# A change to a kernel

A Trainium2 kernel in Tile. Each change is traced through the code before it is run; then its result is given, and at the end why.

## The inputs

From the reference program:

~~~python
D_MODEL = 1024
BATCH = 1
SEQ = 256
DEPTH = 1
MEM_LEN = 256
HEAD_DIM = 64
LRU_WIDTH = D_MODEL // 2
LRU_BLOCKS = 8
LRU_BLOCK_W = LRU_WIDTH // LRU_BLOCKS
CONV_W = 4
LRU_C = 8.0
MOBA_HEADS = 4
MOBA_WIDTH = MOBA_HEADS * HEAD_DIM
MOBA_BLOCK = 256
MOBA_TOPK = 3
Q_CHUNK = 128
MEM_HEADS = 4
MEM_WIDTH = MEM_HEADS * HEAD_DIM
MIX_WIDTH = LRU_WIDTH + MOBA_WIDTH + MEM_WIDTH
IN_WIDTH = 2 * LRU_WIDTH + 3 * MOBA_WIDTH + MEM_WIDTH
D_FF = ((8 * D_MODEL // 3 + 127) // 128) * 128
NORM_EPS = 1e-6
kernel_name = "hymba_rglru_moba_memxattn_macaron"
_drawn_inputs = setup_inputs
def setup_inputs(seed: int = 0) -> dict:
    key = jax.random.key(seed)
    ks = jax.random.split(key, 24)
    def normal(k, shape, scale):
        return jax.random.normal(k, shape, jnp.float32) * scale
    def gain(k, n):
        return 1.0 + 0.02 * jax.random.normal(k, (DEPTH, n), jnp.float32)
    u = jax.random.uniform(ks[12], (DEPTH, LRU_WIDTH), jnp.float32, minval=0.9, maxval=0.999)
    a0 = u ** (1.0 / LRU_C)
    lam = jnp.log(a0) - jnp.log1p(-a0)
    return {
        "x": normal(ks[0], (BATCH, SEQ, D_MODEL), 1.0),
        "mem": normal(ks[1], (BATCH, MEM_LEN, D_MODEL), 1.0),
        "ffn1_norm": gain(ks[2], D_MODEL),
        "ffn1_w_in": normal(ks[3], (DEPTH, D_MODEL, 2 * D_FF), D_MODEL ** -0.5),
        "ffn1_w_out": normal(ks[4], (DEPTH, D_FF, D_MODEL), D_FF ** -0.5),
        "mix_norm": gain(ks[5], D_MODEL),
        "mem_norm": gain(ks[6], D_MODEL),
        "w_in": normal(ks[7], (DEPTH, D_MODEL, IN_WIDTH), D_MODEL ** -0.5),
        "lru_conv_w": normal(ks[8], (DEPTH, CONV_W, LRU_WIDTH), CONV_W ** -0.5),
        "lru_conv_b": normal(ks[9], (DEPTH, LRU_WIDTH), 0.01),
        "lru_a_w": normal(ks[10], (DEPTH, LRU_BLOCKS, LRU_BLOCK_W, LRU_BLOCK_W), LRU_BLOCK_W ** -0.5),
        "lru_a_b": normal(ks[11], (DEPTH, LRU_BLOCKS, LRU_BLOCK_W), 0.01),
        "lru_x_w": normal(ks[13], (DEPTH, LRU_BLOCKS, LRU_BLOCK_W, LRU_BLOCK_W), LRU_BLOCK_W ** -0.5),
        "lru_x_b": normal(ks[14], (DEPTH, LRU_BLOCKS, LRU_BLOCK_W), 0.01),
        "lru_lambda": lam,
        "moba_q_norm": gain(ks[15], HEAD_DIM),
        "moba_k_norm": gain(ks[16], HEAD_DIM),
        "mem_w_kv": normal(ks[17], (DEPTH, D_MODEL, 2 * MEM_WIDTH), D_MODEL ** -0.5),
        "mem_q_norm": gain(ks[18], HEAD_DIM),
        "mem_k_norm": gain(ks[19], HEAD_DIM),
        "w_out": normal(ks[20], (DEPTH, MIX_WIDTH, D_MODEL), MIX_WIDTH ** -0.5),
        "ffn2_norm": gain(ks[21], D_MODEL),
        "ffn2_w_in": normal(ks[22], (DEPTH, D_MODEL, 2 * D_FF), D_MODEL ** -0.5),
        "ffn2_w_out": normal(ks[23], (DEPTH, D_FF, D_MODEL), D_FF ** -0.5),
    }
def setup_inputs(seed=0):
    import zlib
    import numpy as np
    out = dict(_drawn_inputs(seed))
    spreads = {}
    factors = {'ffn1_norm': 6.277,
     'mix_norm': 6.405,
     'mem_norm': 8.0,
     'lru_conv_b': 9.424,
     'lru_a_b': 64.0,
     'lru_x_b': 55.219,
     'moba_q_norm': 8.0,
     'moba_k_norm': 8.0,
     'mem_q_norm': 8.0,
     'mem_k_norm': 8.0,
     'ffn2_norm': 21.656}
    for name, (base, spread) in spreads.items():
        noise = np.random.default_rng([zlib.crc32(name.encode()), seed]).standard_normal(out[name].shape)
        drawn = base * np.exp(spread * noise) if base else spread * noise
        out[name] = __import__('jax').numpy.asarray(drawn.astype(out[name].dtype))
    for name, factor in factors.items():
        out[name] = (out[name] * factor).astype(out[name].dtype)
    return out
~~~

## The kernel

This version passes the check below. Parts that the changes do not touch are left out, as marked.

~~~python
from contextlib import ExitStack, contextmanager
import concourse.bass as bass
import concourse.tile as tile
from concourse import mybir
from concourse._compat import with_exitstack
from concourse.masks import make_identity
F32 = mybir.dt.float32
F32R = mybir.dt.float32r
I32 = mybir.dt.int32
AF = mybir.ActivationFunctionType
OP = mybir.AluOpType
AX = mybir.AxisListType
P = 128
D = 1024
SEQ = 256
NT = SEQ // P
KT = D // P
DFF = 2816
FC = 256
NFC = DFF // FC
HD = 64
NH = 4
LRU = 512
CT = LRU // P
EPS = 1e-6
NEG = -1e30
RAW_BUFS = 3
HOOKS = (0, 6, 9)
# ... lines 29 to 41 stand in the diff
@with_exitstack
def hymba_layer(ctx, tc, x, mem, ffn1_norm, ffn1_w_in, ffn1_w_out, mix_norm, mem_norm, w_in,
                lru_conv_w, lru_conv_b, lru_a_w, lru_a_b, lru_x_w, lru_x_b, lru_lambda,
                moba_q_norm, moba_k_norm, mem_w_kv, mem_q_norm, mem_k_norm, w_out,
                ffn2_norm, ffn2_w_in, ffn2_w_out, out):
    nc = tc.nc
    pool = lambda name, bufs=1, **kw: ctx.enter_context(tc.tile_pool(name=name, bufs=bufs, **kw))
    cst = pool("cst")
# ... lines 50 to 53 left out
    hlp = pool("hl", HL_BUFS)
# ... lines 55 to 57 left out
    big = pool("big", 6)
    ps_h = pool("ps_h", 2, space=bass.MemoryType.PSUM)
    ps_t = pool("ps_t", 2, space=bass.MemoryType.PSUM)
    ps_o = pool("ps_o", 4, space=bass.MemoryType.PSUM)
    mm = nc.tensor.matmul
# ... lines 63 to 65 left out
    @contextmanager
    def in_order():
        traced = nc.cur_bb.bb.instructions
        at = len(traced)
        yield
        last = {}
        for i in traced[at:]:
            if i.engine in last:
                tc.add_manual_dep(i, last[i.engine], mybir.DependencyInfo(
                    mybir.DependencyClass.NoSync, mybir.DependencyReason.DATA), reason="in_order")
            last[i.engine] = i.name
    now, marks, tasks = [0], {}, []
    def at(name, fn, *args):
        tasks.append((marks["kv"] + PLAN[name], fn, args))
    def run_tasks():
        while due := [t for t in tasks if t[0] <= now[0]]:
# ... lines 82 to 90 stand in the diff
            self.tiles, self.loads, self.raw = tiles, loads, None
        def load(self, part=None):
            if self.raw is None:
                self.raw = rawp.tile([P, 2048], F32, name="raw")
                self.todo = self.loads(self.raw)
            n = len(self.todo) if part is None else part
            for dst, src in self.todo[:n]:
                nc.sync.dma_start(dst, src)
            self.todo = self.todo[n:]
        def halve(self, i, ways=1, pool_ways=()):
            raw = self.raw[:, i * 1024:(i + 1) * 1024]
            hi = hlp.tile([P, 1024], F32R, name="whi")
            lo = hlp.tile([P, 1024], F32R, name="wlo")
            for w in range(ways):
                s = slice(w * 1024 // ways, (w + 1) * 1024 // ways)
                nc.scalar.activation(hi[:, s], raw[:, s], AF.Copy)
                sub = nc.gpsimd.tensor_sub if w in pool_ways else nc.vector.tensor_sub
                sub(lo[:, s], raw[:, s], hi[:, s].bitcast(F32))
                k = self.tiles // 2
                yield hi.rearrange("p (k n) -> p k n", k=k), lo.rearrange("p (k n) -> p k n", k=k)
    def finish(steps):
        for u in steps:
            pass
        return u
    def in_unit(w, c0s, width, k0, single=False):
        wv = w[0].rearrange("(k p) n -> p k n", p=P)
        def loads(raw):
# ... lines 118 to 121 left out
            return [(v[:, :, s], wv[:, k0:k0 + 4, c0:c0 + width]) for s, c0 in enumerate(c0s)]
# ... lines 123 to 126 left out
    def split(dh, dl, src):
        nc.scalar.activation(dh, src, AF.Copy)
        nc.vector.tensor_sub(dl, src, dh.bitcast(F32))
    def rsqrt(ss, n, count, out):
        v = sm.tile([P, n], F32, name="var", tag="var")
        nc.gpsimd.tensor_scalar(v, ss, 1.0 / count, EPS, op0=OP.mult, op1=OP.add)
        nc.gpsimd.tensor_tensor(out, v, mhalf[:, :n], op=OP.pow)
    def row_scale(a, name):
        scr = cm.tile([P, D], mybir.dt.bfloat16, name="scr", tag="scr", bufs=1)
        ss = sm.tile([P, 1], F32, name="ss", tag="ss")
        nc.scalar.activation(scr, a, AF.Square, accum_out=ss)
        keep = sm.tile([P, 1], F32, name=name, tag="keep", bufs=16)
        rsqrt(ss, 1, D, keep)
        return keep
    def transposed(a, g, t, pre, src_pool=None):
        return finish(transposed_steps(a, g, t, pre, src_pool))
    def transposed_steps(a, g, t, pre, src_pool=None):
        pl = src_pool or xtp
        h = pl.tile([P, KT, P], F32R, name=f"{pre}h{t}", tag=f"xh{t}" if src_pool is None else "big")
        l = pl.tile([P, KT, P], F32R, name=f"{pre}l{t}", tag=f"xl{t}" if src_pool is None else "big")
        ps, ss = [], []
        for b in range(2):
            p = ps_t.tile([P, 4, P], F32, name="tp", tag="tp")
            ps.append(p)
            for k in range(4):
                nc.tensor.transpose(p[:, k, :], a[:, (4 * b + k) * P:(4 * b + k + 1) * P], ident)
            yield h, l
        for b in range(2):
            s = cm.tile([P, 4, P], F32, name="xg", tag="xg")
            ss.append(s)
            nc.vector.tensor_mul(s, ps[b], g[:, 4 * b:4 * b + 4, None].to_broadcast([P, 4, P]))
            yield h, l
        for b in range(2):
            nc.scalar.activation(h[:, 4 * b:4 * b + 4, :], ss[b], AF.Copy)
            yield h, l
        for b in range(2):
            ks = slice(4 * b, 4 * b + 4)
            nc.vector.tensor_sub(l[:, ks, :], ss[b], h[:, ks, :].bitcast(F32))
            yield h, l
    stream = []
    def project(units, xT, use, wide=False):
        hs = {}
        high, low = ((0, 0),), ((0, 1), (1, 0))
        def part(q):
            def go(u, ts=range(NT), parts=high + low):
                for t in ts:
                    if t not in hs:
                        hs[t] = (ps_o if wide else ps_h).tile([P, 512], F32, name="h", tag="o" if wide else "h")
                    x = xT()[t]
                    for k in range(2):
# ... lines 177 to 185 stand in the diff
    def ffn(xT, rs, w1, w2, first, done, hooks={}):
        st = {}
        def begin():
            st["cx"] = ExitStack()
            st["ff"] = st["cx"].enter_context(tc.tile_pool(name="ff", bufs=2))
            st["rh"], st["rr"] = [], []
            for t in range(NT):
                a = sm.tile([P, 1], F32, name="rh", tag="keep", bufs=16)
                nc.vector.tensor_scalar(a, rs[t], 0.5, None, op0=OP.mult)
                b = sm.tile([P, 1], F32, name="rr", tag="keep", bufs=16)
                nc.vector.tensor_mul(b, a, rs[t])
                st["rh"].append(a)
                st["rr"].append(b)
            st["o"] = [[None, None], [None, None]]
        def use(c):
            def go(t, h):
                if c == 0 and t == 0:
                    begin()
                ff = st["ff"]
                th = ff.tile([P, FC], F32, name="th", tag="th")
                nc.scalar.activation(th, h[:, :FC], AF.Tanh, scale=st["rh"][t])
                s1 = ff.tile([P, FC], F32, name="s1", tag="s1")
                nc.vector.scalar_tensor_tensor(s1, th, 1.0, h[:, :FC], op0=OP.add, op1=OP.mult)
                g = ff.tile([P, FC], F32, name="g", tag="g", bufs=3)
                nc.vector.scalar_tensor_tensor(g, h[:, FC:], st["rr"][t], s1, op0=OP.mult, op1=OP.mult)
                st["g", c, t] = g
                if c == 0 and t == 1:
                    turn(0)
            return go
        def turn(c):
            ff = st["ff"]
            p = ps_t.tile([P, 2, NT, P], F32, name="tp", tag="tp")
            for t in range(NT):
                for k in range(2):
                    nc.tensor.transpose(p[:, k, t, :], st["g", c, t][:, k * P:(k + 1) * P], ident)
            gh = ff.tile([P, 2, NT, P], F32R, name="gh", tag="gh")
            gl = ff.tile([P, 2, NT, P], F32R, name="gl", tag="gl")
            split(gh, gl, p)
            st["gT", c] = gh, gl
        def rows(c, k, t, hfs, u):
            gh, gl = st["gT", c]
            for hf in hfs:
                if c == k == 0:
                    st["o"][t][hf] = ps_o.tile([P, 512], F32, name="o", tag="o")
            for g, parts in ((gh, (0, 1)), (gl, (0,))):
                for hf in hfs:
                    for j in parts:
                        mm(st["o"][t][hf], lhsT=g[:, k, t, :], rhs=u[j][:, 0, hf * 512:(hf + 1) * 512],
                           start=c == k == 0 and g is gh and j == 0, stop=c == NFC - 1 and k == 1 and g is gl)
        def second(c, k):
            def go(u):
                if c < NFC - 1:
                    for t in range(NT):
                        rows(c, k, t, (0, 1), u)
                    if k == (c < NFC - 2):
                        turn(c + 1)
                    if k == 1:
                        hooks.get(c, lambda: None)()
                elif k == 0:
                    st["u"] = u
                else:
                    for t in range(NT):
                        for hf in range(2):
                            rows(c, 0, t, (hf,), st["u"])
                            rows(c, 1, t, (hf,), u)
                        done(t, st["o"][t])
                    st["cx"].close()
            return go
        for c in range(NFC):
            units = [in_unit(w1, (c * FC, DFF + c * FC), FC, k0, first and c == 0) for k0 in (0, 4)]
            project(units, xT, use(c), c == 1)
# ... lines 257 to 261 left out
    ident = cst.tile([P, P], F32, name="ident")
# ... lines 263 to 273 left out
        p = ps_t.tile([P, n], F32, name="tp", tag="tp")
# ... lines 275 to 278 left out
    cols = {}
# ... lines 280 to 285 left out
    def parameters():
# ... lines 287 to 296 left out
        rows = cst.tile([n, P], F32, name="prm")
        at = 0
        for name, src, k in srcs:
# ... lines 300 to 309 left out
        for name, w in (("wa", lru_a_w), ("wx", lru_x_w)):
            wt = cst.tile([P, CT, P], F32, name=name)
            nc.gpsimd.memset(wt, 0.0)
            for i in range(2):
                nc.sync.dma_start(wt[i * HD:(i + 1) * HD, :, i * HD:(i + 1) * HD],
                                    w[0].rearrange("(c s) i o -> s i c o", s=2)[i])
            cols[name] = wt
        for name in ("ba", "bx"):
            h = cst.tile([P, CT], F32, name=name + "h")
            nc.vector.tensor_scalar(h, cols[name], 0.5, None, op0=OP.mult)
            cols[name + "h"] = h
        h = cst.tile([P, CT], F32, name="ban")
        nc.vector.tensor_scalar(h, cols["ba"], -1.0, None, op0=OP.mult)
        cols["ban"] = h
        for name, q, k in (("gb", "nq", "nk"), ("gc", "nmq", "nmk")):
            h = cst.tile([P, 1], F32, name=name)
            nc.vector.scalar_tensor_tensor(h, cols[q], 0.125, cols[k], op0=OP.mult, op1=OP.mult)
            cols[name] = h
        lam = cols["lam"]
        t0 = cst.tile([P, CT], F32, name="sp0")
        nc.scalar.activation(t0, lam, AF.Abs)
        e0 = cst.tile([P, CT], F32, name="sp1")
        nc.scalar.activation(e0, t0, AF.Exp, scale=-1.0)
        d0 = cst.tile([P, CT], F32, name="sp2")
        nc.vector.tensor_scalar(d0, e0, 2.0, None, op0=OP.add)
        nc.vector.reciprocal(d0, d0)
        y0 = cst.tile([P, CT], F32, name="sp3")
        nc.vector.tensor_mul(y0, e0, d0)
        y2 = cst.tile([P, CT], F32, name="sp4")
        nc.vector.tensor_mul(y2, y0, y0)
        acc = cst.tile([P, CT], F32, name="sp5")
        nc.vector.tensor_scalar(acc, y2, 1.0 / 17, None, op0=OP.mult)
        for m in (15, 13, 11, 9, 7, 5, 3):
            nc.vector.scalar_tensor_tensor(acc, acc, 1.0 / m, y2, op0=OP.add, op1=OP.mult)
        nc.vector.scalar_tensor_tensor(acc, acc, 1.0, y0, op0=OP.add, op1=OP.mult)
        nl = cst.tile([P, CT], F32, name="sp6")
        nc.vector.tensor_scalar(nl, lam, -1.0, 0.0, op0=OP.mult, op1=OP.max)
        sp2 = cst.tile([P, CT], F32, name="sp7")
        nc.vector.scalar_tensor_tensor(sp2, acc, 2.0, nl, op0=OP.mult, op1=OP.add)
        spm4 = cst.tile([P, CT], F32, name="sp8")
        nc.vector.tensor_scalar(spm4, sp2, -4.0, None, op0=OP.mult)
        nc.vector.tensor_scalar(sp2, sp2, 2.0, None, op0=OP.mult)
        cols["sp2"], cols["spm4"] = sp2, spm4
        dist = cm.tile([P, P], F32, name="dist", tag="xg")
        nc.gpsimd.iota(dist, pattern=[[-1, P]], base=0, channel_multiplier=1, allow_small_or_imprecise_dtypes=True)
        b_diag = cst.tile([P, NH, P], F32, name="b_diag")
        b_low = cst.tile([P, NH, P], F32, name="b_low")
        for i, h in enumerate(ORDER):
            slope = 2.0 ** (-8.0 * (h + 1) / NH)
            nc.gpsimd.tensor_scalar(b_low[:, i, :], dist, -slope, -slope * P, op0=OP.mult, op1=OP.add)
            nc.gpsimd.tensor_scalar(b_diag[:, i, :], dist, -slope, None, op0=OP.mult)
            nc.gpsimd.affine_select(out=b_diag[:, i, :], in_=b_diag[:, i, :], compare_op=OP.is_ge, fill=NEG,
                                    base=0, pattern=[[-1, P]], channel_multiplier=1)
        cols["b_diag"], cols["b_low"] = b_diag, b_low
    x1, xT1, r2 = [None, None], [None, None], [None, None]
    def after1(t, o):
        x1[t] = resp.tile([P, D], F32, name=f"xb{t}", tag="res")
        for hf in range(2):
            cs = slice(hf * 512, (hf + 1) * 512)
            nc.vector.scalar_tensor_tensor(x1[t][:, cs], o[hf], 0.5, xs[t][:, cs], op0=OP.mult, op1=OP.add)
        xT1[t] = transposed(x1[t], cols["g2"], t, "b")
        r2[t] = row_scale(x1[t], f"r2_{t}")
    mT, rm = [None, None], [None, None]
    def memory(t):
        a = resp.tile([P, D], F32, name=f"mem{t}", tag="res")
        nc.sync.dma_start(a, mem2d[t * P:(t + 1) * P, :])
        mT[t] = transposed(a, cols["gm"], t, "m", big)
        rm[t] = row_scale(a, f"rm_{t}")
    ffn(lambda: xT, r1, ffn1_w_in, ffn1_w_out, True, after1,
        {HOOKS[0]: lambda: later(parameters), HOOKS[1]: lambda: later(memory, 0), HOOKS[2]: lambda: later(memory, 1)})
    mix = ExitStack()
    L = {}
    def heads_T(name, src, n, dsts):
        wk = L["wk"]
# ... lines 384 to 403 stand in the diff
        return e
    def evac_heads(h, r, name, t):
        e = L["wk"].tile([P, 2 * NH, HD + 1], F32, name=f"{name}{t}", tag=name, bufs=2)
        nc.gpsimd.memset(e[:, :, HD:], 1.0)
        nc.scalar.activation(e[:, :, :HD], h.rearrange("p (h d) -> p h d", d=HD), AF.Copy, scale=r)
        return e
    def use_kv(t, h):
        if t == 0:
            L["wk"] = mix.enter_context(tc.tile_pool(name="mx", bufs=2))
            L["mkT"] = L["wk"].tile([P, 2, SEQ], F32, name="mkT", tag="mkT", bufs=1)
            L["mv"] = []
        e = evac_heads(h, rm[t], "mkv", t)
        at(f"mk{t}", heads_T, f"mk{t}", e[:, :NH, :HD], NH, [(L["mkT"][:, :, t * P:(t + 1) * P], None)])
        L["mv"].append(e[:, NH:, :])
    marks["kv"] = len(stream)
    project([in_unit(mem_w_kv, (0,), 512, k0) for k0 in (0, 4)], lambda: mT, use_kv, wide=False)
    def mix_in(c0, use):
        project([in_unit(w_in, (c0,), 512, k0) for k0 in (0, 4)], lambda: xT1, use)
    def use_x(t, h):
        if t == 0:
            xc = L["xc"] = xcp.tile([P, CT, 3 + SEQ], F32, name="xc")
            nc.gpsimd.memset(xc[:, :, 0:3], 0.0)
# ... lines 426 to 475 stand in the diff
        for c in range(CT):
# ... lines 477 to 561 stand in the diff
                rs = sm.tile([P, NH, 1], F32, name="rsum", tag="rsum", bufs=8)
                nc.vector.reciprocal(rs, ys[t][:, :, HD:])
                y = wk.tile([P, 2, 2, HD], F32, name="yn", tag=f"hsq{NH}")
                nc.vector.tensor_mul(y.rearrange("p j i d -> p i j d"),
# ... lines 566 to 634 stand in the diff
        for i, parts in ((0, (0, 1)), (1, (0,))):
            for hf in hfs:
                for j in parts:
                    mm(L["o"][t][hf], lhsT=y[i][:, k, t * P:(t + 1) * P], rhs=u[j][:, 0, hf * 512:(hf + 1) * 512],
                       start=first and i == j == 0, stop=last and i == 1)
    def out_part(name, k, first):
        def go(u):
            if first:
# ... lines 643 to 649 stand in the diff
        def go(u):
            held.append((name, k, u))
            if len(held) < 4:
                return
            now[0] = marks["kv"] + 24
            run_tasks()
            for t in range(NT):
                x2[t] = resp.tile([P, D], F32, name=f"xd{t}", tag="res")
                for hf in range(2):
                    for n, (y, i, w) in enumerate(held):
                        out_rows(L[y], i, t, (hf,), w, False, n == 3)
                    cs = slice(hf * 512, (hf + 1) * 512)
                    nc.vector.tensor_add(x2[t][:, cs], L["o"][t][hf], x1[t][:, cs])
                xT2[t] = transposed(x2[t], cols["g3"], t, "c")
                r3[t] = row_scale(x2[t], f"r3_{t}")
            mix.close()
        return go
    for r0, fns in ((512, [out_part("yb", k, k == 0) for k in range(2)]),
                    (0, [out_part("ya", k, False) for k in range(2)]),
                    (256, [out_held("ya", k) for k in (2, 3)]),
                    (768, [out_held("yc", k) for k in range(2)])):
        unit = out_unit(w_out, r0)
        stream.extend((unit, k, fn) for k, fn in enumerate(fns))
    def after2(t, o):
        for hf in range(2):
            y = big.tile([P, 512], F32, name="fin", tag="big")
            cs = slice(hf * 512, (hf + 1) * 512)
            nc.vector.scalar_tensor_tensor(y, o[hf], 0.5, x2[t][:, cs], op0=OP.mult, op1=OP.add)
            nc.sync.dma_start(out2d[t * P:(t + 1) * P, cs], y)
    ffn(lambda: xT2, r3, ffn2_w_in, ffn2_w_out, False, after2)
    order = []
    for u, _, _ in stream:
        if u not in order:
            order.append(u)
    loaded = [0]
    def load_ahead(i):
        done = order.index(stream[i][0]) if i < len(stream) else len(order)
        while loaded[0] < min(len(order), done + RAW_BUFS):
            order[loaded[0]].load()
            loaded[0] += 1
    def start():
# ... lines 691 to 697 left out
        load_ahead(0)
        step = lambda g, n: [next(g) for _ in range(n)][-1]
        halves = [stream[i][0].halve(stream[i][1], 2, POOL[i]) for i in range(4)]
        go = [stream[i][2] for i in range(4)]
        early = cst.tile([P, 1], F32, name="early")
        nc.vector.memset(early, 0.0)
        nc.scalar.activation(early, early, AF.Tanh)
        g1 = rows_T(gr, KT, "g1")
        x0 = transposed_steps(xs[0], g1, 0, "a")
        x1_ = transposed_steps(xs[1], g1, 1, "a")
        us = [step(halves[0], 2)]
        xT[0] = step(x0, 5)
        go[0](us[0], (0,), ((0, 0),))
        step(x0, 3)
        step(x1_, 2)
        go[0](us[0], (0,), ((0, 1), (1, 0)))
        us.append(step(halves[1], 2))
        xT[1] = step(x1_, 2)
        go[1](us[1], (0,))
        step(x1_, 4)
        go[0](us[0], (1,))
        go[1](us[1], (1,))
        for i in (2, 3):
            us.append(step(halves[i], 2))
        go[2](us[2])
        for t in range(NT):
            r1[t] = row_scale(xs[t], f"r1_{t}")
        go[3](us[3])
# ... lines 726 to 745 stand in the diff
            order_kept.close()
            marks["mixer"] = False
        ready[i] = None
_INS = ["x", "mem", "ffn1_norm", "ffn1_w_in", "ffn1_w_out", "mix_norm", "mem_norm", "w_in",
        "lru_conv_w", "lru_conv_b", "lru_a_w", "lru_a_b", "lru_x_w", "lru_x_b", "lru_lambda",
        "moba_q_norm", "moba_k_norm", "mem_w_kv", "mem_q_norm", "mem_k_norm", "w_out",
        "ffn2_norm", "ffn2_w_in", "ffn2_w_out"]
_OUT = ((1, SEQ, D), "float32")
def kernel(**inputs):
# ... lines 755 to 758 left out
    arrays, args = {}, []
    for name in _INS:
        a = np.ascontiguousarray(inputs[name])
        arrays[f"in_{name}"] = a
        args.append(nc.dram_tensor(f"in_{name}", a.shape, mybir.dt.from_np(a.dtype), kind="ExternalInput").ap())
    o = nc.dram_tensor("out_0", _OUT[0], mybir.dt.from_np(np.dtype(_OUT[1])), kind="ExternalOutput").ap()
    with tile.TileContext(nc) as tc:
        hymba_layer(tc, *args, o)
    r = run_bass_kernel_spmd(nc, [arrays], core_ids=[0])
    return r.results[0]["out_0"]
~~~

## The check

Each version is built for the chip and then run in the instruction-level simulator with its race detector on. The run must end, and the outputs must be finite and agree with the reference within bounds. A version can fail by a data race, a semaphore race, a deadlock, NaN or inf, wrong values, a read of memory that it has not written, or a refusal by the build. The simulator fills memory that was never written with NaN and refuses most reads of bytes that still belong to an earlier tile. Tile gives a tile its slot at its first write; tiles of one tag take their slots in the order in which the code first writes them, while other ready work may be reordered; a deadlock over slots is found when the kernel is built.

## Change 1, to the kernel above

~~~diff
--- before.py
+++ after.py
@@ -29,13 +29,20 @@
 HL_BUFS = 7
 AHEAD = 3
 POOL = ((0, 1), (), (), ())
-PLAN = dict(mk0=4, mk0_n=5, mk0_t=6, mk1=4, mk1_n=5, mk1_t=6.5, lx0=8.5, lx1=9, conv0=9.5, conv1=9.5, conv2=10, conv3=10,
-            gate_a=12, gate_x=12.5, lru0=13.5, lru1=14.5, lru2=15.5, lru3=16.5, lru4=17, lru5=18, lru6=18.5,
-            qk0=12, qk0_n=13, qk0_t=13.5, qk1=12.5, qk1_n=13.5, qk1_t=14, sb0=14.5, sb1=15,
-            vc0=16, vc0_n=17, vc0_t=17.5, vc1=16.5, vc1_n=17.5, vc1_t=18, sc0=18.5, sc1=19,
-            yb0=16.5, yb1=17, yb2=17.5, yb3=18, yb4=18.5, yb5=19, yc0=20.5, yc1=21, yc2=21.5, yc3=22, yc4=22.5, yc5=23,
-            g0=20, g1=20.5, out0=21, out1=21.5)
-DEEP = (-4, 16, 6)
+PLAN = dict(
+    mk0=4.2, mk0_r=4.5, mk0_n=5.3, mk0_t=6, mk0_c=6.25, mk1=4.2, mk1_r=4.6, mk1_n=5.6, mk1_t=6.75, mk1_c=7, lx0=8.5,
+    lx0_c=8.75, lx1=9, lx1_c=9.25, conv0=9.5, conv1=10, gate_a=12, gate_a_r=12.2, gate_x=12.5, gate_x_r=12.8,
+    lead=17, rate=13.5, rate_d=14, decay=14.75, newton0=15.5, newton1=15.75, newton2=16, newton3=16.5, root=16.5,
+    drive=17.25, drive2=17.75, scan0=18.5, scan1=19, qk0=12, qk0_r=12.25, qk0_n=13.25, qk0_t=13.75, qk0_c=14,
+    qk1=12.4, qk1_r=12.75, qk1_n=13.75, qk1_t=14.25, qk1_c=14.5, sb0=14.75, sb0_m=15, sb0_e=15.5, sb1=15,
+    sb1_m=15.5, sb1_e=16, vc0=16, vc0_r=16.25, vc0_n=17, vc0_t=17.5, vc0_c=17.75, vc1=16.5, vc1_r=16.75, vc1_n=17.5,
+    vc1_t=18, vc1_c=18.25, sc0=18.5, sc0_m=18.75, sc0_e=19.2, sc1=19, sc1_m=19.25, sc1_e=19.75, yb_p0=16.75,
+    yb_p1=17, yb_p2=17.5, yb_p3=18, yb_c0=17, yb_c1=17.25, yb_c2=17.75, yb_c3=18.25, yb_y0=17.5, yb_y1=17.75,
+    yb_y2=18.25, yb_y3=18.75, yb_n=19, yb_t=19.5, yb_s=19.6, yc_p0=20.5, yc_p1=20.75, yc_p2=21, yc_p3=21.5,
+    yc_c0=20.75, yc_c1=21, yc_c2=21.25, yc_c3=21.75, yc_y0=21, yc_y1=21.5, yc_y2=22, yc_y3=22.5, yc_n=22.75,
+    yc_t=23.25, yc_s=23.4, g0=19.9, g0_t=20, g0_m=20.3, out0=20.75, out0_m=21, g1=20.4, g1_t=20.6, g1_m=20.9,
+    out1=21.25, out1_m=21.5)
+SPLIT = [n - 6 for n in range(28)]
 ORDER = (0, 2, 1, 3)
 GELU_C = 0.7978845608028654
 GELU_K = 0.044715
@@ -82,9 +89,9 @@
             task = min(due, key=lambda t: t[0])
             tasks.remove(task)
             task[1](*task[2])
-    def between(t):
-        if t == 0 and marks.get("mixer"):
-            now[0] += 0.5
+    def between(steps):
+        if marks.get("mixer"):
+            now[0] += steps
             run_tasks()
     class Unit:
         def __init__(self, tiles, loads):
@@ -177,9 +184,9 @@
                         for i, j in parts:
                             mm(hs[t], lhsT=x[i][:, 2 * q + k, :], rhs=u[j][:, k, :],
                                start=q == k == i == j == 0, stop=q == 3 and k == 1 and i == 1)
-                    if q == 3:
-                        use(t, hs[t])
-                    between(t)
+                        if q == 3 and k == 1:
+                            use(t, hs[t])
+                        between(0.25)
             return go
         for q in range(4):
             stream.append((units[q // 2], q % 2, part(q)))
@@ -384,20 +391,26 @@
         sq = wk.tile([P, n, HD], F32, name="hsq", tag=f"hsq{n}")
         nc.scalar.activation(sq, src, AF.Square)
         ss = sm.tile([P, n], F32, name="hss", tag="hss")
-        nc.vector.tensor_reduce(ss, sq, axis=AX.X, op=OP.add)
         r = sm.tile([P, n], F32, name="hr", tag="hr")
-        rsqrt(ss, n, HD, r)
-        at(name + "_n", lambda: nc.vector.tensor_mul(sq, src, r[:, :, None].to_broadcast([P, n, HD])))
-        at(name + "_t", turn_heads, sq.rearrange("p h d -> p (h d)"), n, dsts)
-    def turn_heads(qf, n, dsts):
-        p = ps_t.tile([P, n // 2, P], F32, name="tp", tag="tp")
-        for j in range(n // 2):
-            nc.tensor.transpose(p[:, j, :], qf[:, j * P:(j + 1) * P], ident)
-        for i, (dst, gain) in enumerate(dsts):
-            if gain is None:
-                nc.scalar.activation(dst, p[:, 2 * i:2 * i + 2, :], AF.Copy)
-            else:
-                nc.scalar.activation(dst, p[:, 2 * i:2 * i + 2, :], AF.Copy, scale=gain[:, 0:1])
+        def reduce():
+            nc.vector.tensor_reduce(ss, sq, axis=AX.X, op=OP.add)
+            rsqrt(ss, n, HD, r)
+            at(name + "_n", norm)
+        def norm():
+            nc.vector.tensor_mul(sq, src, r[:, :, None].to_broadcast([P, n, HD]))
+            at(name + "_t", turn)
+        def turn():
+            p = ps_t.tile([P, n // 2, P], F32, name="tp", tag="tp")
+            for j in range(n // 2):
+                nc.tensor.transpose(p[:, j, :], sq[:, 2 * j:2 * j + 2, :].rearrange("p h d -> p (h d)"), ident)
+            at(name + "_c", copy, p)
+        def copy(p):
+            for i, (dst, gain) in enumerate(dsts):
+                if gain is None:
+                    nc.scalar.activation(dst, p[:, 2 * i:2 * i + 2, :], AF.Copy)
+                else:
+                    nc.scalar.activation(dst, p[:, 2 * i:2 * i + 2, :], AF.Copy, scale=gain[:, 0:1])
+        at(name + "_r", reduce)
     def evac(h, r, name, tag="ev", bufs=3):
         e = L["wk"].tile([P, 512], F32, name=name, tag=tag, bufs=bufs)
         nc.scalar.activation(e, h, AF.Copy, scale=r)
@@ -426,50 +439,60 @@
         e = evac(h, r2[t], f"lx{t}")
         at(f"lx{t}", turn_x, t, e)
     def turn_x(t, e):
-        xc = L["xc"]
         p = ps_t.tile([P, CT, P], F32, name="tp", tag="tp")
         for c in range(CT):
             nc.tensor.transpose(p[:, c, :], e[:, c * P:(c + 1) * P], ident)
-        nc.scalar.activation(xc[:, :, 3 + t * P:3 + (t + 1) * P], p, AF.Copy)
+        at(f"lx{t}_c", copy_x, t, p)
+    def copy_x(t, p):
+        nc.scalar.activation(L["xc"][:, :, 3 + t * P:3 + (t + 1) * P], p, AF.Copy)
         if t == 1:
-            for c in range(CT):
-                at(f"conv{c}", conv, c)
+            at("conv0", conv, (0, 1))
+            at("conv1", conv, (2, 3))
             at("gate_a", gates, "a")
             at("gate_x", gates, "x")
-    def conv(c):
+    def conv(cs):
         xc, cw, cb = L["xc"], cols["cw"], cols["cb"]
-        if c == 0:
+        if cs[0] == 0:
             L["xb"] = big.tile([P, CT, SEQ], F32, name="xb", tag="big")
-        xb = L["xb"][:, c, :]
-        nc.vector.tensor_scalar(xb, xc[:, c, 3:3 + SEQ], cw[:, 3 * CT + c:3 * CT + c + 1], cb[:, c:c + 1],
-                                op0=OP.mult, op1=OP.add)
+        xb = L["xb"]
+        for c in cs:
+            nc.vector.tensor_scalar(xb[:, c, :], xc[:, c, 3:3 + SEQ], cw[:, 3 * CT + c:3 * CT + c + 1], cb[:, c:c + 1],
+                                    op0=OP.mult, op1=OP.add)
         for j in (2, 1, 0):
-            nc.vector.scalar_tensor_tensor(xb, xc[:, c, j:j + SEQ], cw[:, j * CT + c:j * CT + c + 1], xb,
-                                           op0=OP.mult, op1=OP.add)
+            for c in cs:
+                nc.vector.scalar_tensor_tensor(xb[:, c, :], xc[:, c, j:j + SEQ], cw[:, j * CT + c:j * CT + c + 1],
+                                               xb[:, c, :], op0=OP.mult, op1=OP.add)
     def gates(name):
         xb = L["xb"]
         if name == "a":
             L["er"] = big.tile([P, CT, SEQ], F32, name="er", tag="big")
         g = L["t" + name] = big.tile([P, CT, SEQ], F32, name="t" + name, tag="big")
         w, bh = cols["w" + name], cols["b" + name + "h"]
+        ps = []
         for half in range(2):
             p = ps_o.tile([P, 2, SEQ], F32, name="gp", tag="o")
             for j in range(2):
                 c = 2 * half + j
                 mm(p[:, j, :], lhsT=w[:, c, :], rhs=xb[:, c, :], start=True, stop=True)
-            for j in range(2):
-                c = 2 * half + j
-                nc.scalar.activation(g[:, c, :], p[:, j, :], AF.Tanh, scale=0.5, bias=bh[:, c:c + 1])
+            ps.append(p)
+        def read():
+            for c in range(CT):
+                p = ps[c // 2][:, c % 2, :]
+                nc.scalar.activation(g[:, c, :], p, AF.Tanh, scale=0.5, bias=bh[:, c:c + 1])
                 if name == "a":
-                    nc.scalar.activation(L["er"][:, c, :], p[:, j, :], AF.Relu, scale=-1.0, bias=cols["ban"][:, c:c + 1])
-        if name == "x":
-            for n, fn in enumerate((rate, decay, decay2, root, drive, drive2, scan)):
-                at(f"lru{n}", fn)
+                    nc.scalar.activation(L["er"][:, c, :], p, AF.Relu, scale=-1.0, bias=cols["ban"][:, c:c + 1])
+            if name == "x":
+                at("rate", rate)
+                at("lead", lead)
+        at(f"gate_{name}_r", read)
     def rate():
         er, ta = L["er"], L["ta"]
         nc.scalar.activation(er, er, AF.Exp, scale=-1.0)
         nc.scalar.activation(ta, ta, AF.Abs)
-        nc.vector.scalar_tensor_tensor(ta, ta, 1.0, er, op0=OP.add, op1=OP.mult)
+        at("rate_d", rate2)
+    def rate2():
+        nc.vector.scalar_tensor_tensor(L["ta"], L["ta"], 1.0, L["er"], op0=OP.add, op1=OP.mult)
+        at("decay", decay)
     def decay():
         ta = L["ta"]
         th = L["th"] = big.tile([P, CT, SEQ], F32, name="lth", tag="big")
@@ -477,85 +500,101 @@
             nc.scalar.activation(th[:, c, :], ta[:, c, :], AF.Tanh, scale=cols["sp2"][:, c:c + 1])
         for c in range(CT):
             nc.scalar.activation(ta[:, c, :], ta[:, c, :], AF.Exp, scale=cols["spm4"][:, c:c + 1])
-    def decay2():
+        at("newton0", newton, 0)
+    def newton(n):
         ea, th = L["ta"], L["th"]
-        m = L["m"] = big.tile([P, CT, SEQ], F32, name="lm", tag="big")
-        nc.vector.tensor_scalar(ea, ea, 1.0, None, op0=OP.add)
-        nc.vector.scalar_tensor_tensor(m, th, 1.0, ea, op0=OP.add, op1=OP.mult)
-        nc.vector.scalar_tensor_tensor(m, m, 4.0, ea, op0=OP.subtract, op1=OP.mult)
+        if n == 0:
+            L["m"] = big.tile([P, CT, SEQ], F32, name="lm", tag="big")
+            nc.vector.tensor_scalar(ea, ea, 1.0, None, op0=OP.add)
+        m = L["m"]
+        if n == 1:
+            nc.vector.scalar_tensor_tensor(m, th, 1.0, ea, op0=OP.add, op1=OP.mult)
+            at("root", root)
+        if n == 2:
+            nc.vector.scalar_tensor_tensor(m, m, 4.0, ea, op0=OP.subtract, op1=OP.mult)
+        if n == 3:
+            nc.vector.tensor_scalar(ea, m, -0.5, -1.0, op0=OP.mult, op1=OP.add)
+            at("drive", drive)
+            return
+        at(f"newton{n + 1}", newton, n + 1)
     def root():
         nc.scalar.activation(L["th"], L["th"], AF.Sqrt)
+        L["rooted"] = True
+    def lead():
+        nc.vector.scalar_tensor_tensor(L["tx"], L["tx"], 1.0, L["xb"], op0=OP.add, op1=OP.mult)
+        L["led"] = True
     def drive():
-        ea, m, tx = L["ta"], L["m"], L["tx"]
-        nc.vector.tensor_scalar(ea, m, -0.5, -1.0, op0=OP.mult, op1=OP.add)
-        nc.vector.scalar_tensor_tensor(tx, tx, 1.0, L["xb"], op0=OP.add, op1=OP.mult)
-    def drive2():
-        th, m, tx = L["th"], L["m"], L["tx"]
+        assert L["rooted"] and L["led"]
+        th, m = L["th"], L["m"]
         nc.vector.scalar_tensor_tensor(m, m, -0.25, th, op0=OP.mult, op1=OP.mult)
         nc.vector.memset(m[:, :, 0:1], 0.5)
-        nc.vector.tensor_mul(m, m, tx)
-    def scan():
+        at("drive2", drive2)
+    def drive2():
+        nc.vector.tensor_mul(L["m"], L["m"], L["tx"])
+        at("scan0", scan, (0, 1))
+        at("scan1", scan, (2, 3))
+    def scan(cs):
         hl = L["hl"] = L["xc"][:, :, 3:]
-        for c in range(CT):
+        for c in cs:
             nc.vector.tensor_tensor_scan(hl[:, c, :], L["ta"][:, c, :], L["m"][:, c, :], 0.0, op0=OP.mult, op1=OP.add)
     mix_in(0, use_x)
-    def softmax_rows(s, w, from_psum):
+    def exps(pr, s, nm):
+        for h in range(NH):
+            nc.scalar.activation(pr[:, h, :], s[h // 2][:, h % 2, :] if s else pr[:, h, :], AF.Exp, bias=nm[:, h:h + 1])
+    def scores(name, t, q, k, w, masked):
+        pr = L["wk"].tile([P, NH, w], F32, name="pr", tag="pr", bufs=3)
         nm = sm.tile([P, NH], F32, name="nm", tag="nm")
-        if from_psum:
-            pr = L["wk"].tile([P, NH, w], F32, name="pr", tag="pr", bufs=3)
-            for j in range(2):
-                nc.vector.tensor_reduce(nm[:, 2 * j:2 * j + 2], s[j], axis=AX.X, op=OP.max, negate=True)
-        else:
-            pr = s
-            nc.vector.tensor_reduce(nm, s, axis=AX.X, op=OP.max, negate=True)
-        for h in range(NH):
-            i = s[h // 2][:, h % 2, :] if from_psum else s[:, h, :]
-            nc.scalar.activation(pr[:, h, :], i, AF.Exp, bias=nm[:, h:h + 1])
-        return pr
-    def moba_scores(t):
-        w = (t + 1) * P
-        pr = L["wk"].tile([P, NH, w], F32, name="pr", tag="pr", bufs=3)
+        ss = []
         for i in range(2):
             s = ps_o.tile([P, 2, w], F32, name="s", tag="o")
             rows = slice(i * HD, (i + 1) * HD)
             for j in range(2):
-                mm(s[:, j, :], lhsT=L["qT"][rows, j, t * P:(t + 1) * P], rhs=L["kT"][rows, j, :w], start=True, stop=True)
-            hs = slice(2 * i, 2 * i + 2)
-            if t:
-                nc.vector.tensor_add(pr[:, hs, :P], s[:, :, :P], cols["b_low"][:, hs, :])
-            nc.vector.tensor_add(pr[:, hs, t * P:], s[:, :, t * P:], cols["b_diag"][:, hs, :])
-        L["pb"].append(softmax_rows(pr, w, False))
-    def mem_scores(t):
-        ss = []
-        for i in range(2):
-            s = ps_o.tile([P, 2, SEQ], F32, name="s", tag="o")
-            rows = slice(i * HD, (i + 1) * HD)
-            for j in range(2):
-                mm(s[:, j, :], lhsT=L["cT"][rows, j, t * P:(t + 1) * P], rhs=L["mkT"][rows, j, :], start=True, stop=True)
+                mm(s[:, j, :], lhsT=L[q][rows, j, t * P:(t + 1) * P], rhs=L[k][rows, j, :w], start=True, stop=True)
             ss.append(s)
-        L["pc"].append(softmax_rows(ss, SEQ, True))
+        def highest():
+            for i, s in enumerate(ss):
+                hs = slice(2 * i, 2 * i + 2)
+                if masked and t:
+                    nc.vector.tensor_add(pr[:, hs, :P], s[:, :, :P], cols["b_low"][:, hs, :])
+                if masked:
+                    nc.vector.tensor_add(pr[:, hs, t * P:], s[:, :, t * P:], cols["b_diag"][:, hs, :])
+                else:
+                    nc.vector.tensor_reduce(nm[:, hs], s, axis=AX.X, op=OP.max, negate=True)
+            if masked:
+                nc.vector.tensor_reduce(nm, pr, axis=AX.X, op=OP.max, negate=True)
+            at(f"{name}{t}_e", raised)
+        def raised():
+            exps(pr, None if masked else ss, nm)
+            L[name].append(pr)
+        at(f"{name}{t}_m", highest)
     def attend(name, pr, v, causal, y_pool, y_tag):
         wk = L["wk"]
-        pT, ys = [], []
+        pT, ys, done = {}, [], []
         def turn(x):
+            assert len(L[pr]) == NT
             p = ps_t.tile([P, NT, NT, P], F32, name="tp", tag="tp")
             for t in range(NT):
                 for k in range(t + 1 if causal else NT):
                     nc.tensor.transpose(p[:, t, k, :], L[pr][t][:, x, k * P:(k + 1) * P], ident)
-            o = wk.tile([P, NT, NT, P], F32, name="pT", tag="pT")
+            at(f"{name}_c{x}", copy, x, p)
+        def copy(x, p):
+            o = pT[x] = wk.tile([P, NT, NT, P], F32, name="pT", tag="pT")
             if causal:
                 nc.scalar.activation(o[:, 0, 0, :], p[:, 0, 0, :], AF.Copy)
                 nc.scalar.activation(o[:, 1], p[:, 1], AF.Copy)
             else:
                 nc.scalar.activation(o, p, AF.Copy)
-            pT.append(o)
+            at(f"{name}_y{x}", product, x)
         def product(x):
-            if x == 0:
+            if not ys:
                 ys.extend(y_pool.tile([P, NH, HD + 1], F32, name="y", tag=y_tag) for _ in range(NT))
             for t in range(NT):
                 n = t + 1 if causal else NT
                 for k in range(n):
                     mm(ys[t][:, x, :], lhsT=pT[x][:, t, k, :], rhs=L[v][k][:, ORDER[x], :], start=k == 0, stop=k == n - 1)
+            done.append(x)
+            if len(done) == NH:
+                at(f"{name}_n", end)
         def end():
             yn = []
             for t in range(NT):
@@ -566,69 +605,68 @@
                                      ys[t][:, :, :HD].rearrange("p (i j) d -> p i j d", i=2),
                                      rs.rearrange("p (i j) o -> p i j o", i=2).to_broadcast([P, 2, 2, HD]))
                 yn.append(y)
-            at(name + "5", turn_y, yn)
+            at(f"{name}_t", turn_y, yn)
         def turn_y(yn):
             p = ps_t.tile([P, 2, SEQ], F32, name="tp", tag="tp")
             for t in range(NT):
                 for j in range(2):
                     nc.tensor.transpose(p[:, j, t * P:(t + 1) * P], yn[t][:, j].rearrange("p i d -> p (i d)"), ident)
+            at(f"{name}_s", parts, p)
+        def parts(p):
             yy = big.tile([P, 2, 2, SEQ], F32R, name=name, tag="big")
             split(yy[:, 0], yy[:, 1], p)
             L[name] = yy[:, 0], yy[:, 1]
-        pieces = (((turn, 0), (turn, 1)), ((product, 0), (turn, 2)), ((product, 1), (turn, 3)), ((product, 2),), ((product, 3),))
-        for n, piece in enumerate(pieces):
-            def do(n=n, piece=piece):
-                for fn, x in piece:
-                    fn(x)
-                if n == 4:
-                    end()
-            at(f"{name}{n}", do)
+        for x in range(NH):
+            at(f"{name}_p{x}", turn, x)
     def use_qk(t, h):
         if t == 0:
             L["qT"] = L["wk"].tile([P, 2, SEQ], F32, name="qT", tag="qT", bufs=1)
             L["kT"] = L["wk"].tile([P, 2, SEQ], F32, name="kT", tag="kT", bufs=1)
-            L["pb"] = []
+            L["sb"] = []
         e = evac(h, r2[t], f"qk{t}").rearrange("p (h d) -> p h d", d=HD)
         ts_ = slice(t * P, (t + 1) * P)
         at(f"qk{t}", heads_T, f"qk{t}", e, 2 * NH, [(L["qT"][:, :, ts_], cols["gb"]), (L["kT"][:, :, ts_], None)])
-        at(f"sb{t}", moba_scores, t)
+        at(f"sb{t}", scores, "sb", t, "qT", "kT", (t + 1) * P, True)
     mix_in(2 * LRU, use_qk)
     def use_vc(t, h):
         if t == 0:
             L["cT"] = L["wk"].tile([P, 2, SEQ], F32, name="cT", tag="cT", bufs=1)
-            L["v"], L["pc"] = [], []
+            L["v"], L["sc"] = [], []
         e = evac_heads(h, r2[t], "vc", t)
         L["v"].append(e[:, :NH, :])
         at(f"vc{t}", heads_T, f"vc{t}", e[:, NH:, :HD], NH, [(L["cT"][:, :, t * P:(t + 1) * P], cols["gc"])])
-        at(f"sc{t}", mem_scores, t)
+        at(f"sc{t}", scores, "sc", t, "cT", "mkT", SEQ, False)
         if t == 1:
-            attend("yb", "pb", "v", True, ps_o, "o")
-            attend("yc", "pc", "mv", False, ps_h, "h")
+            attend("yb", "sb", "v", True, ps_o, "o")
+            attend("yc", "sc", "mv", False, ps_h, "h")
     mix_in(2 * LRU + 512, use_vc)
     def use_g(t, h):
         wk = L["wk"]
-        if t == 0:
-            L["gy"] = [None, None]
         e = evac(h, r2[t], f"lg{t}", tag="lg", bufs=2)
         sq = wk.tile([P, LRU], F32, name="gsq", tag="ev", bufs=3)
         nc.scalar.activation(sq, h, AF.Square, scale=r2[t])
-        at(f"g{t}", gelu, t, e, sq)
-        at(f"out{t}", lru_out, t)
-    def gelu(t, e, sq):
-        nc.vector.scalar_tensor_tensor(sq, sq, 1.0 / GELU_K, e, op0=OP.add, op1=OP.mult)
-        nc.scalar.activation(sq, sq, AF.Tanh, scale=GELU_C * GELU_K)
-        nc.vector.scalar_tensor_tensor(e, sq, 1.0, e, op0=OP.add, op1=OP.mult)
-        L["gy"][t] = e
-    def lru_out(t):
-        if t == 0:
-            L["ya"] = [big.tile([P, CT, SEQ], F32R, name=f"ya{i}", tag="big") for i in range(2)]
-        ts_ = slice(t * P, (t + 1) * P)
-        p = ps_t.tile([P, CT, P], F32, name="tp", tag="tp")
-        for c in range(CT):
-            nc.tensor.transpose(p[:, c, :], L["gy"][t][:, c * P:(c + 1) * P], ident)
-        ya = L["wk"].tile([P, CT, P], F32, name="ya", tag="ev", bufs=3)
-        nc.vector.scalar_tensor_tensor(ya, p, 0.5, L["hl"][:, :, ts_], op0=OP.mult, op1=OP.mult)
-        split(L["ya"][0][:, :, ts_], L["ya"][1][:, :, ts_], ya)
+        def cube():
+            nc.vector.scalar_tensor_tensor(sq, sq, 1.0 / GELU_K, e, op0=OP.add, op1=OP.mult)
+            at(f"g{t}_t", tanh)
+        def tanh():
+            nc.scalar.activation(sq, sq, AF.Tanh, scale=GELU_C * GELU_K)
+            at(f"g{t}_m", product)
+        def product():
+            nc.vector.scalar_tensor_tensor(e, sq, 1.0, e, op0=OP.add, op1=OP.mult)
+            at(f"out{t}", turn)
+        def turn():
+            p = ps_t.tile([P, CT, P], F32, name="tp", tag="tp")
+            for c in range(CT):
+                nc.tensor.transpose(p[:, c, :], e[:, c * P:(c + 1) * P], ident)
+            at(f"out{t}_m", gate, p)
+        def gate(p):
+            if "ya" not in L:
+                L["ya"] = [big.tile([P, CT, SEQ], F32R, name=f"ya{i}", tag="big") for i in range(2)]
+            ts_ = slice(t * P, (t + 1) * P)
+            ya = wk.tile([P, CT, P], F32, name="ya", tag="ev", bufs=3)
+            nc.vector.scalar_tensor_tensor(ya, p, 0.5, L["hl"][:, :, ts_], op0=OP.mult, op1=OP.mult)
+            split(L["ya"][0][:, :, ts_], L["ya"][1][:, :, ts_], ya)
+        at(f"g{t}", cube)
     mix_in(LRU, use_g)
     x2, xT2, r3 = [None, None], [None, None], [None, None]
     def out_rows(y, k, t, hfs, u, first, last):
@@ -643,7 +681,7 @@
                 L["o"] = [[ps_o.tile([P, 512], F32, name="o", tag="o") for _ in range(2)] for _ in range(NT)]
             for t in range(NT):
                 out_rows(L[name], k, t, (0, 1), u, first, False)
-                between(t)
+                between(0.5)
         return go
     held = []
     def out_held(name, k):
@@ -726,20 +764,24 @@
         return us
     with in_order():
         ready = start()
+    def split_next():
+        u, half, _ = stream[len(ready)]
+        ready.append(finish(u.halve(half)))
+        load_ahead(len(ready))
     order_kept = ExitStack()
     for i, (_, _, consume) in enumerate(stream):
         step = i - marks["kv"]
         if step == 0:
             marks["mixer"] = True
             order_kept.enter_context(in_order())
-        ahead = DEEP[2] if DEEP[0] <= step < DEEP[1] else AHEAD
-        while len(ready) < min(len(stream), i + 1 + ahead):
-            u, half, _ = stream[len(ready)]
-            ready.append(finish(u.halve(half)))
-            load_ahead(len(ready))
+            tasks.extend((i + p, split_next, ()) for p in sorted(SPLIT)[len(ready) - i:])
         now[0] = i
         if step >= 0:
             run_tasks()
+        while len(ready) < (min(len(stream), i + 1 + AHEAD) if step < 0 or step > 27 else 0):
+            split_next()
+        while step < 0 and len(ready) < marks["kv"] + sum(p <= step for p in SPLIT):
+            split_next()
         if i > 3:
             consume(ready[i])
         if step == 27:
~~~

### Trace

1. The hunks, in order.
- `PLAN` gets finer times and `DEEP` becomes `SPLIT` (-6..21, 28 entries).
- `between(steps)` advances `now` by its argument. `part` calls it four times per stream entry with 0.25, and calls `use` at `q == 3 and k == 1`.
- `heads_T` becomes reduce/norm/turn/copy (tags hsq, hss, hr, tp).
- `turn_x`, `conv` and `gates` are cut (tp, big, PSUM "o").
- The LRU chain is cut into rate2, newton0-3, lead, drive, drive2 and two scans.
- Both score functions become `scores`/`highest`/`raised` (pr, nm, "o").
- `attend` chains turn/copy/product/end/turn_y/parts (tp, pT, "o", "h", hsq4, big).
- `use_g` is chained (lg, ev, tp, big).
- `out_part` calls `between(0.5)`. The main loop schedules `split_next` as tasks (raw, whi, wlo).

2. Stream positions after `kv`: kv 0-3, x 4-7, qk 8-11, vc 12-15, g 16-19, out 20-27. In a project entry `use(0)` runs at i+0.25 and `use(1)` at i+0.75; the last `between` makes `now` i+1. With default parts, the t1, k1 matmuls precede that call, so the entry's weights have all been traced. The start-up calls pass subsets of parts only for `go[0]`, whose q is 0, so `use` in `go[3]` still sees finished sums. Closed.

3. Does weight splitting overrun `HL_BUFS = 7`? At step -6 the target is `marks["kv"] + 1`: live units -6..0, seven. At -2: -2..4, seven. At -1: `ready` is kv+6, and the unit `st["u"] = u` from step -2 is still held, so units -2..5 make eight. The eighth waits for matmuls traced later. The old code reached the same length there (`i + 1 + 6` = kv+6). No in-order edge binds this region, and the held unit's matmuls need no later split, so ready matmuls free the slot.

4. At step 0, `sorted(SPLIT)[len(ready) - i:]` is `[6:]`, first value 0. It splits unit 6: live 0..6, seven. The task due at i+1 runs in entry i's last `between`, after its matmuls. Middle trip: due at 10, splits unit 16, live 10..16. Last: due at 21, splits unit 27, live 21..27. Then none until step 28, so the four units in `held` (24-27) exceed nothing. At 28, `step > 27` resumes after the held matmuls. `load_ahead(len(ready))` keeps three raws: done, done+1, done+2. Closed.

5. heads_T. mk0 runs at 4.25, 4.5, 5.5, 6, 6.25; mk1 ends at 7. qk0's copy is at 14, qk1's at 14.5; `sb0` is 14.75 and `sb1` 15, so `qT` and `kT` are written first. vc copies land at 17.75 and 18.25, before `sc0` at 18.5. The source e tiles (ev, three slots) are lx 7.25/7.75, then qk 11.25/11.75, read through norm at 13.75. Two hsq tiles per tag are live at most. `sq[:, 2 * j:2 * j + 2, :]` is 128 contiguous columns. Closed.

6. LRU values. xb is written at 9.5 and 10 and read at 12. gate_a reads at 12.25, gate_x at 13; then rate 13.5, rate2 14, decay 14.75, newton0 15.5 (`ea + 1`), newton1 15.75 (m from unrooted th), newton2 16, and root and newton3 at 16.5. Root is scheduled only by newton1, so th is read before its square root replaces it. `lead` at 17 precedes `drive` at 17.25, satisfying `assert L["rooted"] and L["led"]`. newton3 overwrites ea after newton2's read, the old order. drive2 17.75, scans 18.5 and 19; `gate` reads hl at 21. Closed.

7. The big tag, six slots. The four mT tiles end at step 3. xb, er, ta, tx, lth and m then make six; er ends at 14, before m's first write at 15.75. xb ends at 17, th at 17.25, tx at 17.75, ta and m at 19. yb is written at 19.75, ya at 21, yc by 23.5. Closed.

8. PSUM "o", four slots. Gates use two at 12 and two at 12.5. sb0 and sb1 fill four at 15 and are read at 15 and 15.5. The yb `ys` take two at 17.5, sc0 two at 18.5, sc1 two more at 19. Can sc1 deadlock? At 19 the tie runs sc1 before `yb_n`, since sc1 is older in `tasks`. The sc1 matmul waits for `end`'s vector reads, traced just after. Those need product 3 (18.75), earlier on TensorE, and earlier vector work such as scan1. None needs sc1, so there is no cycle.

9. `out_part` first writes two o tiles at 20 and two at 20.5. `L["yb"]` is set at 19.75 (`yb_s=19.6`). All readers are traced before that allocation. `yc` uses the two h slots from 21; the g projection was evacuated at 19.75 and ffn2 starts at 28. Closed.

10. The tp tag, two slots, in yb. At 17, turn 1 precedes copy 0: two live. At 17.5, turn 2 and vc0: two, copied at 17.75. At 18, vc1 and turn 3: two, copied at 18.25.

11. tp around 21 is tighter, because out entries advance by 0.5. At `now` 21 the order is: g1_t, yc turn 1, out0's turn, yc copy 0, g1_m, split 21, turn 2, then copy 1, out0_m and y0. out0's turn is a third tile, waiting for copy 0. ScalarE work before copy 0 is g1's tanh, independent of out0. Turn 2 waits for copy 1 or `gate`. ScalarE before copy 1 includes split 21, whose slot needs unit 20's matmuls, traced before any of these transposes. No ring closes.

12. pT, two slots: copy 2 (17.75) follows product 0 (17.5); copy 3 (18.25) follows product 1 (17.75). yc keeps the order y0 21, c2 21.25, y1 21.5, c3 21.75. pr, three slots: sb0 and sb1 are last read at 18; sc0's first write is at 19.25. The asserts `len(L[pr]) == NT` hold: sb1_e 16 before 16.75, sc1_e 19.75 before 20.5. The causal copy skips p[:, 0, 1], which nothing reads. nm for sb1 is written before sb0's exps at 15.5; `sm`'s buffer count is left out, but those exps need no later vector result, so even one slot closes no ring.

13. `L["ya"]` is complete at 21.5, before its first use at 22. `L["yc"]` is set by 23.5, before `held` is drained at 27 and `mix.close()`. Engines are legal: PSUM is read by ScalarE and VectorE only, and GpSimd stays on SBUF, as the Trainium skill's PSUM page requires. Each `ys` accumulation finishes before the next starts in its bank, so that page's bit-clearing rule does no harm.

14. The riskiest new accesses are sc1's PSUM allocation ahead of `yb_n` and the third tp tile at 20.75. Both wait on instructions independent of them. The forecast is a pass; the remaining doubt is slot handling under the kept order.

Verdict before the run: it passes the check (chance of passing: 84 in 100).

### Result

The version deadlocked.

~~~text
DeadlockException: Deadlock detected!
Tile whi_417 (needed by I-419, InstActivation from kernel.py::113) is waiting for a slot of tag 'whi' (without tag= or offset=, a tile's tag is its name) of pool 'hl' (bufs=7); all of that tag's slots are held by whi_381, whi_385, whi_391, whi_395, whi_402, whi_406, whi_413.
Tile h_1010 (needed by I-1011, InstMatmult from kernel.py::185) is waiting for a slot of tag 'h' (without tag= or offset=, a tile's tag is its name) of pool 'ps_h' (bufs=2); all of that tag's slots are held by h_1003, h_915.
Tile g_968 (needed by I-969, InstTensorScalarPtr from kernel.py::217) is waiting for a slot of tag 'g' (without tag= or offset=, a tile's tag is its name) of pool 'ff' (bufs=3); all of that tag's slots are held by g_861, g_873, g_956.
Tile raw_421 (needed by I-422, InstDMACopy from kernel.py::105) is waiting for a slot of tag 'raw' (without tag= or offset=, a tile's tag is its name) of pool 'raw' (bufs=3); all of that tag's slots are held by raw_389, raw_399, raw_410.
If the tiles on a line above must be live at the same time, raise bufs= for their tag or give some of them another tag.
  line 807, in kernel: with tile.TileContext(nc) as tc:
~~~

## Trying a fix

The message says whi_417 waits while seven earlier whi tiles hold all slots of tag whi in pool hl; raw_421, on its own line, waits behind three raws. The change's second `while` sets this off: its target is `marks["kv"] + sum(p <= step for p in SPLIT)`. SPLIT begins at -6, so at every earlier step the sum is zero, yet the target is already `marks["kv"]`. At i = 0, with four units ready, it therefore splits every remaining unit before kv, although `consume` starts only at i = 4. Step 3 of the trace began at -6 and missed this. The waits on h_1010 and g_968 belong to work traced after that flood; the exact ring likely rests on left-out lines. The repair must keep the AHEAD window until SPLIT's first step; bounding this loop does that without more buffers.

~~~diff
--- before.py
+++ after.py
@@ -781,5 +781,5 @@
         while len(ready) < (min(len(stream), i + 1 + AHEAD) if step < 0 or step > 27 else 0):
             split_next()
-        while step < 0 and len(ready) < marks["kv"] + sum(p <= step for p in SPLIT):
+        while SPLIT[0] <= step < 0 and len(ready) < marks["kv"] + sum(p <= step for p in SPLIT):
             split_next()
         if i > 3:
~~~

Before step -6 only the AHEAD loop now splits, so four units are live. From -6 the target is i + 7: seven units, and eight only at step -1, a length the passing kernel also reached. Step 0 still finds kv + 6 ready, so the task slice is unchanged. The risk is a second deadlock in the ordered mixer, hidden so far, around the tp and o slots; the counts there appear to close. Chance of passing: 76 in 100.

The patched version passed the check.

The run confirms that bounding the second loop removes the deadlock, and that the ordered mixer closes no other ring; the patched version was not run on a chip. How the `h` and `g` waits joined the ring is not shown, since the try left that to left-out lines. The patch cures the fault without adding order or giving up any part of the change. It relies on `SPLIT` ascending, as it is written.

## Why change 1 failed

The rule comes from the code: a split look-ahead has to move with the entry being consumed where the matmuls that free the slots cannot run while the later splits wait, since `HL_BUFS` bounds the halves that can wait for their matmuls. Before the change `i + 1 + ahead` gave that at every step. The new target does so only once `SPLIT` has begun, and its guard did not ask for that.

On a chip. The build stops while the instructions are being ordered, so no program exists and nothing reaches a chip.

The trace in hindsight. Step 3 went wrong. It opened with "At step -6 the target is `marks["kv"] + 1`" and counted live units from there, without evaluating the loop at the steps before. The loop's guard was only `step < 0`, so its first trip is i = 0. Evaluating the target there against the four units in `us` shows dozens of splits: eleven FFN chunks with four input entries each give 44, and only four of them were ready.

The live counts at -6 and -2 were those that the change set out to have, and the patched version has them. What is false is the conclusion drawn for the splits before step 0. The argument that ready matmuls free the slot was made for one extra unit at -1 and does not cover this backlog.

The counts in step 4 are not touched by this fault, since `len(ready) - i` is 6 at step 0 in either case. Step 14 left only a general doubt about "slot handling under the kept order", and the stall arose before that kept region. The trace named no second fault, and the patched version met none in the check.

To carry over. When a look-ahead limit becomes an absolute target plus a count, evaluate it at the first loop trip, before the count's first entry applies. Compare the number of tiles then traced without a consumer with the tag's `bufs`. A count above `bufs` is not yet a deadlock, as the eight units at step -1 show; it calls for a check that the consumers which free the slots can run while the later tiles wait.
